# A change to a kernel

A Trainium2 kernel in raw Bass. Each change is traced through the code before it is run; then its result is given, and at the end why.

## The inputs

From the reference program:

~~~python
D_MODEL = 1024
BATCH = 1
SEQ = 2048
DEPTH = 1
DEC_BATCH = 8
DEC_SEQ = 16
PAST_LEN = 256
CHUNK = 64
LEFT_CHUNKS = 8
LEFT_CONTEXT = LEFT_CHUNKS * CHUNK
MIX_WIDTH = D_MODEL
HEAD_DIM = 64
ATT_WIDTH = MIX_WIDTH // 2
RWKV_WIDTH = MIX_WIDTH - ATT_WIDTH
ATT_HEADS = ATT_WIDTH // HEAD_DIM
RWKV_HEADS = RWKV_WIDTH // HEAD_DIM
MAX_REL_DIST = 128
DECAY_LORA = 64
ICLR_LORA = 64
RMS_EPS = 1e-6
GN_EPS = 64e-5
ATT_COLS = 4 * ATT_WIDTH
RWKV_SHIFT_COLS = 3 * RWKV_WIDTH + DECAY_LORA + ICLR_LORA
IN_COLS = ATT_COLS + RWKV_SHIFT_COLS + RWKV_WIDTH
kernel_name = 'hymba_chunkattn_rwkv7_stream_step'
F32 = jnp.float32
_drawn_inputs = setup_inputs
def setup_inputs(seed: int = 0) -> dict:
    key = jax.random.key(seed)
    ks = jax.random.split(key, 24)
    n = lambda i, shape: jax.random.normal(ks[i], shape, F32)
    win = min(LEFT_CONTEXT, PAST_LEN)
    return {
        'x_prompt': n(0, (BATCH, SEQ, D_MODEL)),
        'x_sample': n(1, (DEC_BATCH, DEC_SEQ, D_MODEL)),
        'cache_attn_k': n(2, (DEPTH, DEC_BATCH, ATT_HEADS, win, HEAD_DIM)),
        'cache_attn_v': n(3, (DEPTH, DEC_BATCH, ATT_HEADS, win, HEAD_DIM)),
        'state_rwkv_wkv': 0.1 * n(4, (DEPTH, DEC_BATCH, RWKV_HEADS, HEAD_DIM, HEAD_DIM)),
        'state_rwkv_shift': n(5, (DEPTH, DEC_BATCH, 1, RWKV_SHIFT_COLS)),
        'norm_gain': 1.0 + 0.05 * n(6, (DEPTH, D_MODEL)),
        'w_in': n(7, (DEPTH, D_MODEL, IN_COLS)) * D_MODEL ** -0.5,
        'q_norm_gain': 1.0 + 0.05 * n(8, (DEPTH, HEAD_DIM)),
        'k_norm_gain': 1.0 + 0.05 * n(9, (DEPTH, HEAD_DIM)),
        'rel_pos_bias': 0.1 * n(10, (DEPTH, ATT_HEADS, 2 * MAX_REL_DIST + 1)),
        'shift_mix': jax.random.uniform(ks[11], (DEPTH, RWKV_SHIFT_COLS), F32),
        'decay_base': jax.random.uniform(ks[12], (DEPTH, RWKV_WIDTH), F32, -6.0, -1.0),
        'decay_lora_up': 0.1 * n(13, (DEPTH, DECAY_LORA, RWKV_WIDTH)),
        'iclr_base': 0.1 * n(14, (DEPTH, RWKV_WIDTH)),
        'iclr_lora_up': n(15, (DEPTH, ICLR_LORA, RWKV_WIDTH)) * ICLR_LORA ** -0.5,
        'key_remove_scale': 0.85 + 0.05 * n(16, (DEPTH, RWKV_WIDTH)),
        'key_iclr_scale': 1.0 + 0.05 * n(17, (DEPTH, RWKV_WIDTH)),
        'bonus_scale': 0.1 * n(18, (DEPTH, RWKV_HEADS, HEAD_DIM)),
        'out_norm_gain': 1.0 + 0.05 * n(19, (DEPTH, RWKV_WIDTH)),
        'out_norm_bias': 0.01 * n(20, (DEPTH, RWKV_WIDTH)),
        'w_out': n(21, (DEPTH, MIX_WIDTH, D_MODEL)) * MIX_WIDTH ** -0.5,
    }
def setup_inputs(seed=0):
    import zlib
    import numpy as np
    out = dict(_drawn_inputs(seed))
    spreads = {}
    factors = {'q_norm_gain': 8.0, 'rel_pos_bias': 8.0, 'out_norm_gain': 3.085, 'out_norm_bias': 23.124}
    for name, (base, spread) in spreads.items():
        noise = np.random.default_rng([zlib.crc32(name.encode()), seed]).standard_normal(out[name].shape)
        drawn = base * np.exp(spread * noise) if base else spread * noise
        out[name] = __import__('jax').numpy.asarray(drawn.astype(out[name].dtype))
    for name, factor in factors.items():
        out[name] = (out[name] * factor).astype(out[name].dtype)
    return out
~~~

## The kernel

This version passes the check below. Parts that the changes do not touch are left out, as marked.

~~~python
import math
from contextlib import ExitStack
import concourse.bass as bass
from concourse import mybir
F32 = mybir.dt.float32
F32R = mybir.dt.float32r
ACT = mybir.ActivationFunctionType
ALU = mybir.AluOpType
AX_X = mybir.AxisListType.X
P = 128
D = 1024
KT = D // P
# ... lines 13 to 16 left out
TILES = 16
DEC = TILES
# ... lines 19 to 55 left out
SIZES = (4, 4, 3, 3, 3)
# ... lines 57 to 61 left out
        blocks, values = [(g, c, None) for c in range(XS_TILES)], [(g, None, a) for a in range(n)]
        at = 5 if g == 0 else 0
        units += blocks[:at]
        for i in range(n):
            units += [blocks[at + i], values[i]]
        units += blocks[at + n:]
    return units
SHIFT_UNITS = shift_units()
def shift_stores(j, before):
    return sum(q % 2 == j for q, (g, c, a) in enumerate(SHIFT_UNITS[:before]) if c is not None)
class Shared:
    def __init__(self, nc, ctx):
        self.nc = nc
        self.base = (nc.sbuf_base + 31) // 32 * 32
        ctx.enter_context(nc.sbuf_tensor("slab", [P, SHARED_W], F32))
        def sem(name):
            return ctx.enter_context(nc.semaphore("n_" + name))
# ... lines 79 to 84 stand in the diff
        self.out_w_loaded, self.out_w_hi, self.out_w_lo = [sem(f"out_w_loaded{i}") for i in range(4)], sem("out_w_hi"), sem("out_w_lo")
        self.g_loaded, self.o_loaded = [[sem(f"{n}{i}") for i in range(2)] for n in ("g_loaded", "o_loaded")]
        self.z_first_hi, self.z_first_lo = sem("z_first_hi"), sem("z_first_lo")
        self.silu_ready, self.z_ready = sem("silu_ready"), sem("z_ready")
        self.k_stored, self.v_stored, self.new_stored, self.att_stored = (sem(n + "_stored") for n in ("k", "v", "new", "att"))
        self.v_stored_by_token = sem("v_stored_by_token")
        self.xs_stored, self.shift_stored = [sem(f"xs_stored{i}") for i in range(2)], sem("shift_stored")
        self.o_stored, self.wkv_stored, self.y_stored = sem("o_stored"), sem("wkv_stored"), [sem(f"y_stored{i}") for i in range(2)]
        self.raw = [self.place(f"raw{i}", [P, KT, P], AT_RAW + i * D) for i in range(2)]
        self.shift_x = self.place("shift_x", [P, 4, KT, P], AT_XT)
        self.shift_w_first = [self.place("shift_w_" + n, [P, SHIFT_W0, KT, P], AT_W + i * SHIFT_W0 * D, F32R) for i, n in enumerate(("hi", "lo"))]
        self.shift_x_first = [self.place("shift_x_" + n, [P, KT, GT, P], AT_X + (2 * i + 1) * GT * D, F32R) for i, n in enumerate(("hi", "lo"))]
        self.xs = [self.place(f"xs{i}", [P, XS_TILES, P], w) for i, w in enumerate((AT_XS0, AT_XS1))]
        self.consts, self.params = self.place("consts", [P, CONST_W], AT_CONSTS), self.place("params", [P, PARAMS_W], AT_PARAMS)
        self.gate_w = [self.place("gate_w_" + n, [P, 2, KT, AW], AT_X + i * KT * D, F32R) for i, n in enumerate(("hi", "lo"))]
        self.gate_x = [self.place("gate_x_" + n, [P, KT, P], AT_GATE_X + i * D, F32R) for i, n in enumerate(("hi", "lo"))]
        self.out_w = [self.place("out_w_" + n, [P, KT, D], AT_X + i * KT * D, F32R) for i, n in enumerate(("hi", "lo"))]
# ... lines 102 to 108 left out
def attention_phase(nc, io, shared):
    with ExitStack() as ctx:
# ... lines 111 to 113 left out
        def sem(name):
            held.append(ctx.enter_context(nc.semaphore("a_" + name)))
            return held[-1]
        def bank(name, n=1):
            return ctx.enter_context(nc.psum_tensor("a_ps_" + name, [P, n * 512], F32))
        QKV = 3 * AW
# ... lines 120 to 143 left out
        w_raw = [words[:, i * QKV:(i + 1) * QKV] for words, n in ((stage, 3), (kT_words, 2), (v_words, 2)) for i in range(n)]
        RAWS = len(w_raw)
# ... lines 146 to 156 left out
        consts_loaded, bias_loaded, bias_less, bias_ready = sem("consts_loaded"), sem("bias_loaded"), sem("bias_less"), sem("bias_ready")
# ... lines 158 to 163 left out
        x_hi_ready, x_lo_ready = sem("x_hi_ready"), sem("x_lo_ready")
# ... lines 165 to 173 left out
        k_stored, v_stored, new_stored = shared.k_stored, shared.v_stored, shared.new_stored
# ... lines 175 to 184 left out
        def _(sp):
# ... lines 186 to 198 left out
            def load_w(k):
                wait(sp, w_lo_ready, k - RAWS + 1)
                sp.dma_start(w_raw[k % RAWS], io["w_in"][0, k * P:(k + 1) * P, 0:QKV]).then_inc(w_loaded[k % RAWS], 16)
# ... lines 202 to 204 left out
            def store_kv(t):
# ... lines 206 to 210 left out
                sp.dma_start(io["v_prompt_new"][0, 0, :, rows, :].rearrange("h s d -> s h d"),
                             v[:, t % RING, :].rearrange("p (h d) -> p h d", h=H)).then_inc(v_stored, 16)
# ... lines 213 to 215 left out
            def load_for_projection():
                sp.wait_ge(xT_stored, 16 * (TILES + 1))
                sp.dma_start(shared.raw[0][:].rearrange("p k n -> p (k n)"), io["w_shift"][0]).then_inc(shared.shift_w_loaded[0], 16)
                sp.wait_ge(x_sumsq, DEC + 1)
                sp.wait_ge(proj_ready, 3 * TILES)
# ... lines 221 to 224 left out
            sp.dma_start(consts[:], io["att_consts"]).then_inc(consts_loaded, 16)
# ... lines 226 to 246 left out
            for t in range(TILES):
# ... lines 248 to 269 left out
            store_o(TILES - 2)
            store_o(TILES - 1)
        @block.gpsimd
        def _(pool):
# ... lines 274 to 278 left out
            def split_lo(n):
                pool.wait_ge(x_hi_ready, n + 1)
                wait(pool, proj_ready, 3 * (n - 1))
                nc.gpsimd.tensor_tensor(x_lo[n % 2][:], xT[n % 3][:], x_hi[n % 2][:].bitcast(F32), ALU.subtract).then_inc(x_lo_ready, 1)
            def norm_x(n):
                pool.wait_ge(row_loaded, 16 * (n + 1))
                pool.wait_ge(x_lo_ready, n + 1)
# ... lines 286 to 297 left out
            pool.wait_ge(x_lo_ready, 1)
            split_lo(1)
            pool.wait_ge(consts_loaded, 16)
# ... lines 301 to 311 left out
            for t in range(TILES):
# ... lines 313 to 321 left out
        def _(act):
# ... lines 323 to 337 left out
            def split_w(k):
                act.wait_ge(w_loaded[k % RAWS], 16 * (k // RAWS + 1))
                nc.scalar.activation(w_hi[:, k, :], w_raw[k % RAWS], ACT.Copy, scale=gainT[:, k:k + 1]).then_inc(w_hi_ready, 1)
# ... lines 341 to 403 left out
            act.wait_ge(consts_loaded, 16)
# ... lines 405 to 418 left out
            for t in range(TILES):
# ... lines 420 to 455 left out
            read_pT(TILES - 1, NP - 1)
            for k in range(2, 4):
                split_shift_x(k)
            read_oT(TILES - 1)
        @block.vector
        def _(dve):
            def split_lo():
                dve.wait_ge(x_hi_ready, 1)
                nc.vector.tensor_tensor(x_lo[0][:], xT[0][:], x_hi[0][:].bitcast(F32), ALU.subtract).then_inc(x_lo_ready, 1)
            def split_w(k):
                dve.wait_ge(w_hi_ready, k + 1)
                nc.vector.scalar_tensor_tensor(out=w_lo[:, k, :], in0=w_raw[k % RAWS], scalar=gainT[:, k:k + 1], in1=w_hi[:, k, :].bitcast(F32),
# ... lines 468 to 513 left out
            dve.wait_ge(consts_loaded, 16)
# ... lines 515 to 520 left out
            for t in range(TILES):
# ... lines 522 to 534 left out
            normalise(TILES - 2)
            invert(TILES - 1)
            for k in range(4):
                split_shift_x(k)
            normalise(TILES - 1)
        @block.tensor
        def _(pe):
            def first_projection():
                pe.wait_ge(x_hi_ready, 1)
                pe.wait_ge(x_lo_ready, 1)
# ... lines 545 to 552 left out
            def projection(n):
                for g in range(3):
                    for k in range(KT):
                        for i, (a, w) in enumerate(((x_hi, w_hi), (x_hi, w_lo), (x_lo, w_hi))):
                            if k == 0 and i == 0:
                                if g == 0:
                                    pe.wait_ge(x_hi_ready, n + 1)
                                    pe.wait_ge(x_lo_ready, n + 1)
# ... lines 561 to 596 left out
            def turn_probs(t, c):
# ... lines 598 to 604 left out
                pe.wait_ge(new_biased, min(s + 2, NP * TILES))
# ... lines 606 to 621 left out
            def turn_o(t):
                pe.wait_ge(oT_ready, t + 1)
                pe.wait_ge(qkT_ready, min(2 * (t + 2), 2 * DEC) + 2)
                wait(pe, out_ready, t if t == TILES - 1 else 0)
# ... lines 626 to 637 left out
            for t in range(TILES):
# ... lines 639 to 663 left out
            weigh_values(TILES - 1, 2)
            turn_o(TILES - 2)
            turn_probs(TILES - 1, 3)
            weigh_values(TILES - 1, 3)
            turn_o(TILES - 1)
# ... lines 669 to 697 left out
def rwkv_projection_phase(nc, io, shared):
    with ExitStack() as ctx:
# ... lines 700 to 702 left out
        def sem(name):
            held.append(ctx.enter_context(nc.semaphore("j_" + name)))
            return held[-1]
# ... lines 706 to 722 left out
        w_raw, xT = shared.raw, shared.shift_x
        x_hi, x_lo = ([shared.shift_x_first[m], at(f"x_{n}1", [P, KT, GT, P], AT_X + 2 * m * GT * D, F32R)] for m, n in enumerate(("hi", "lo")))
        (gate_hi, gate_lo), (gate_x_hi, gate_x_lo) = shared.gate_w, shared.gate_x
        xs_first, r_consts, r_params = shared.xs, shared.consts, shared.params
# ... lines 727 to 733 left out
        x_hi_ready, x_lo_ready = shared.shift_x_hi, shared.shift_x_lo
# ... lines 735 to 737 left out
        v_copied, v_less, v_shared, v_mixed, v_stored = sem("v_copied"), sem("v_less"), sem("v_shared"), sem("v_mixed"), shared.v_stored_by_token
        GROUPS = len(SIZES) - 1
# ... lines 740 to 745 left out
        def prompt_cols(g):
            return (SIZES[g] - (g == GROUPS)) * P
# ... lines 748 to 768 left out
        def kept(eng):
            eng.wait_ge(shared.k_stored, 16 * 4)
            eng.wait_ge(shared.v_stored, 16 * 4)
            eng.wait_ge(shared.new_stored, 16 * 4)
        @block.sync
        def _(sp):
            def load_w(b):
                sp.dma_start(w_raw[b % 2][:].rearrange("p k n -> p (k n)"), io["w_shift"][W_ORDER[b]]).then_inc(w_loaded[b % 2], 16)
# ... lines 777 to 780 left out
            def load_gate_w(i):
                wait(sp, shared.gate_w_lo, i)
                sp.dma_start(w_raw[0][:].rearrange("p k n -> p (k n)"), io["w_gate"][i]).then_inc(shared.gate_w_loaded[i % 2], 16)
# ... lines 784 to 796 left out
            def store_v(t):
                sp.wait_ge(v_mixed, t + 1)
                for n in range(2):
                    tokens = slice(n * CH, (n + 1) * CH)
                    rows = v_raw[t % 2][tokens].rearrange("l (c g d) -> l c g d", g=2, d=HD)
                    for g in range(2):
                        sp.dma_start(io["v_tok"][t, g * CH:(g + 1) * CH, n * PAIRS * HD:(n + 1) * PAIRS * HD].rearrange("l (c d) -> l c d", d=HD),
                                     rows[:, :, g, :]).then_inc(v_stored, 16)
            sp.dma_start(shift_in[:], io["shift_in"]).then_inc(mix_loaded, 16)
            sp.wait_ge(v_zero, 1)
            sp.dma_start(io["v_raw"][0:1, :], v_prev[0:1, :]).then_inc(v_set_up, 16)
            sp.dma_start(io["v_raw_sample"][:, 0, :], io["shift_v"][1:1 + NS, :]).then_inc(v_set_up, 16)
            for b in range(2, SHIFT_TILES):
                sp.wait_ge(w_lo_ready, b - 1)
                if b == 6:
                    sp.wait_ge(shared.att_stored, 16 * TILES)
                load_w(b)
                if b == 3:
                    sp.wait_ge(x_lo_ready, KT)
                    load_x(1)
            sp.dma_start(v_share[:], io["shift_v"][0:1, :].broadcast_to([P, AW])).then_inc(mix_loaded, 16)
            for g in range(GROUPS + 1):
                for q, m, c, a, j, i in units(g):
                    if g == GROUPS and c == 0:
                        load_gate_w(1)
# ... lines 822 to 839 stand in the diff
                    sp.wait_ge(x_lo_ready, KT * (g + 2))
                    if g + 2 <= GROUPS:
                        load_x(g + 2)
                    if g == 1:
                        load_gate_w(0)
                        sp.dma_start(w_raw[1][:], io["xT"][0]).then_inc(shared.gate_x_loaded[0], 16)
                    if g == GROUPS - 1:
                        for j in range(2):
                            sp.wait_ge(stored[j], 16 * shift_stores(j, first_unit[1]))
                        load_xs(0)
            for j in range(2):
                sp.wait_ge(parted[j], mixes(len(SHIFT_UNITS) + j))
            sp.dma_start(io["shift_new"], last_cols[:]).then_inc(last_stored, 16)
            sp.wait_ge(v_raw_stored, 16 * (DEC + 1))
            sp.dma_start(io["shift_v_new"][0:1, :], io["v_raw"][TILES * P:TILES * P + 1, :]).then_inc(last_stored, 16)
            sp.dma_start(io["shift_v_new"][1:1 + NS, :], io["v_raw_sample"][:, SL, :]).then_inc(last_stored, 16)
        @block.gpsimd
# ... lines 857 to 875 left out
        def _(act):
            def split_w(b):
                act.wait_ge(w_loaded[b % 2], 16 * (b // 2 + 1))
                nc.scalar.activation(w_hi[W_ORDER[b]], w_raw[b % 2][:], ACT.Copy).then_inc(w_hi_ready, 1)
# ... lines 880 to 893 left out
            def split_gate_w(i):
                if i == 0:
                    for j in range(2):
                        act.wait_ge(projected[j], done(GROUPS - 1, j))
                act.wait_ge(shared.gate_w_loaded[i % 2], 16 * (i // 2 + 1))
                nc.scalar.activation(gate_hi[:, 0, 2 * i:2 * i + 2, :], w_raw[0][:].rearrange("p k n -> p (k n)").rearrange("p (k n) -> p k n", k=2),
                                     ACT.Copy).then_inc(shared.gate_w_hi, 1)
            def split_gate_x():
                act.wait_ge(shared.gate_x_loaded[0], 16)
                nc.scalar.activation(gate_x_hi[:], w_raw[1][:], ACT.Copy).then_inc(shared.gate_x_hi, 2)
# ... lines 904 to 910 left out
            for g in range(GROUPS + 1):
                for q, m, c, a, j, i in units(g):
# ... lines 913 to 916 left out
                    if a is not None:
                        t = tile_of(g, a)
                        if g == 0:
                            act.wait_ge(x_lo_ready, KT + 4 * (t % 2) + 4)
                        wait(act, v_stored, 64 * (t - 1))
                        nc.scalar.activation(v_raw[t % 2], ps[j][:], ACT.Copy).then_inc(v_copied, 1)
                    else:
# ... lines 924 to 933 left out
                        if g == GROUPS:
# ... lines 935 to 941 left out
                    if g < GROUPS:
                        for k in splits(g, m):
                            split_x(g + 1, k)
                    if g == GROUPS and m in GATE_AT:
                        split_gate_w(GATE_AT.index(m))
                    if g == GROUPS and m == 2:
# ... lines 948 to 950 left out
        def _(dve):
            def split_w(b):
                dve.wait_ge(w_hi_ready, b + 1)
                nc.vector.tensor_tensor(w_lo[W_ORDER[b]], w_raw[b % 2][:], w_hi[W_ORDER[b]].bitcast(F32), ALU.subtract).then_inc(w_lo_ready, 1)
            def split_x(g, k):
                n, hi = tiles_of(g), x_hi[g % 2]
                dve.wait_ge(x_hi_ready, KT * g + k + 1)
                nc.vector.tensor_tensor(x_lo[g % 2][:, k, 0:n, :], xT[:, 0:n, k, :], hi[:, k, 0:n, :].bitcast(F32),
                                        ALU.subtract).then_inc(x_lo_ready, 1)
            def split_gate_w(i):
                dve.wait_ge(shared.gate_w_hi, i + 1)
                nc.vector.tensor_tensor(gate_lo[:, 0, 2 * i:2 * i + 2, :], w_raw[0][:].rearrange("p k n -> p (k n)").rearrange("p (k n) -> p k n", k=2),
                                        gate_hi[:, 0, 2 * i:2 * i + 2, :].bitcast(F32), ALU.subtract).then_inc(shared.gate_w_lo, 1)
            def split_gate_x():
                dve.wait_ge(shared.gate_x_hi, 2)
                nc.vector.tensor_tensor(gate_x_lo[:], w_raw[1][:], gate_x_hi[:].bitcast(F32), ALU.subtract).then_inc(shared.gate_x_lo, 2)
# ... lines 967 to 971 left out
            for g in range(GROUPS + 1):
                for q, m, c, a, j, i in units(g):
# ... lines 974 to 976 left out
                    if c is not None:
# ... lines 978 to 982 left out
                        if g == GROUPS:
# ... lines 984 to 986 left out
                    if g < GROUPS:
                        for k in splits(g, m):
                            split_x(g + 1, k)
                    if g == GROUPS and m in GATE_AT:
                        split_gate_w(GATE_AT.index(m))
                    if g == GROUPS and m == 2:
                        split_gate_x()
        @block.tensor
        def _(pe):
            for g in range(GROUPS + 1):
                n = tiles_of(g)
                for q, m, c, a, j, i in units(g):
# ... lines 999 to 1005 left out
                    for k in range(KT):
                        if m == 0:
                            pe.wait_ge(x_lo_ready, KT * g + k + 1)
# ... lines 1009 to 1021 left out
    while any(a is not None for a in at):
        i = min((a, i) for i, a in enumerate(at) if a is not None)[1]
        at[i] = next(runs[i], None)
def rwkv_phase(nc, io, shared):
    with ExitStack() as ctx:
# ... lines 1027 to 1029 left out
        def sem(name):
            held.append(ctx.enter_context(nc.semaphore("r_" + name)))
            return held[-1]
# ... lines 1033 to 1124 left out
        params_loaded, xs_loaded, states_loaded = shared.params_loaded, shared.xs_loaded, sem("states_loaded")
        r_loaded, v_loaded = sems2("r_loaded"), sems2("v_loaded")
        gate_w_loaded, gate_x_loaded, gate_written, gate_copied = shared.gate_w_loaded, shared.gate_x_loaded, sem("gate_written"), sem("gate_copied")
        gate_stored, w_hi_ready, w_lo_ready, x_hi_ready, x_lo_ready = sems2("gate_stored"), shared.gate_w_hi, shared.gate_w_lo, shared.gate_x_hi, shared.gate_x_lo
# ... lines 1129 to 1167 left out
            return None
        def free_bank(t, name):
            earlier = job_before(t, name)
            if earlier:
                nc.tensor.wait_ge(job_read[earlier[0]], earlier[1] + 1)
            return ps_job[place(name)[0]], job_written[name]
        def written(eng, t, name):
            eng.wait_ge(job_written[name], t + 1)
            return ps_job[place(name)[0]], job_read[name]
        def was_written(eng, t, name):
            wait(eng, job_written[name], t)
        def was_read(eng, t, name):
            eng.wait_ge(job_read[name], t + 1)
        def need(eng, t, *names):
            for n in names:
                eng.wait_ge(ready[n], t + 1)
# ... lines 1184 to 1192 stand in the diff
        def out_bank(j):
            return ps_job[0] if j else ps_gate
        gate_blocks = [(j, slice(k, k + 2)) for j in range(2) for k in range(0, KT, 2)]
        def gate_block(ap):
            return ap.rearrange("p k n -> p (k n)").rearrange("p (k n) -> p k n", k=2)
        XS_STORES = [shift_stores(j, len(SHIFT_UNITS)) for j in range(2)]
        def nothing(t, u, mode):
            return iter(())
        def mode_of(t):
            return "s" if t == DEC else "p"
        AHEAD = 1
        LAST_TAIL = 34
        def later(run, by):
            for key in run:
                yield key + by
        def tiles(eng, front, back, mix=nothing, tail=nothing, gates=nothing, first_gates=nothing, out=nothing):
# ... lines 1209 to 1231 left out
        def arrived(eng, t, u):
            eng.wait_ge(xs_loaded[u], 8 * t + 16 - 8 * u)
        def v_arrived(eng, t, u):
            eng.wait_ge(v_loaded[u], 48 * (t // 2 + 1))
        def r_arrived(eng, t, u):
            wait(eng, r_loaded[u], 8 * t - 8 * u)
        ctx.callback(clear_semaphores, nc, held)
        block = ctx.enter_context(nc.Block())
        @block.sync
        def _(sp):
            def load_xs(t, u, part, loaded):
                sp.dma_start(xs[u][:, part, :], io["xs_T"][part, :, t * P:(t + 1) * P].rearrange("c p n -> p c n")).then_inc(loaded[u], 16)
            def load_gate_w(i):
                sp.dma_start(x_raw[i % 2][:].rearrange("p k n -> p (k n)"), io["w_gate"][i]).then_inc(gate_w_loaded[i % 2], 16)
            def load_gate_x(t):
                sp.dma_start(x_raw[t % 2][:], io["xT"][t]).then_inc(gate_x_loaded[t % 2], 16)
# ... lines 1248 to 1255 stand in the diff
            load_gate_w(last_w)
            sp.wait_ge(w_lo_ready, last_w + 1)
            load_gate_x(1)
            sp.dma_start(states[:], io["state_in"]).then_inc(states_loaded, 16)
            def store_gates(t, j):
                sp.wait_ge(gate_copied, 2 * t + 1 + j)
                sp.dma_start(io["gates"][t * P:(t + 1) * P, j * AW:(j + 1) * AW], gate_out[j][:]).then_inc(gate_stored[j], 16)
# ... lines 1263 to 1269 stand in the diff
            def load_go(n, gate_loaded, att_loaded):
                rows, b = slice(n * P, (n + 1) * P), n % 2
                sp.dma_start(z_gate[b][:].rearrange("p g n -> p (g n)"), io["gates"][rows, :]).then_inc(gate_loaded, 16)
                sp.dma_start(z_att[b][:, 0, :], io["o_att"][rows, :]).then_inc(att_loaded, 16)
                sp.dma_start(z_att[b][:, 1, :], io["o_rwkv"][rows, :]).then_inc(att_loaded, 16)
            def load_x_half(n, j):
                sp.dma_start(gate_out[j][:], rows_of(io["x_prompt"], D)[n * P:(n + 1) * P, OUT_X[j]]).then_inc(x_half_loaded[j], 16)
            def store_y(n, j):
                sp.wait_ge(y_added, 2 * n + j + 1)
                sp.dma_start(rows_of(io["y_prompt"], D)[n * P:(n + 1) * P, OUT_X[j]], gate_out[j][:]).then_inc(y_stored[j], 16)
            def first_out():
                for name in ("B1", "K1", "bonus", "kk_sum"):
                    was_written(sp, DEC + 1, name)
                for j in range(2):
                    sp.wait_ge(gate_stored[j], 16 * 4)
                sp.wait_ge(o_stored, 64 * 4)
                for n in range(2):
                    load_go(n, go_loaded[n], go_loaded[n])
            def gates(t, u, mode):
                if t == DEC:
                    yield 0.5
                    sp.wait_ge(x_lo_ready, 2 * (DEC + 1))
                    load_out_w(0)
                    load_out_w(1)
                for j in range(2):
# ... lines 1295 to 1299 left out
                    if j == 0 and t < DEC:
                        sp.wait_ge(x_lo_ready, 2 * t)
# ... lines 1302 to 1332 left out
            def front(t, u, mode):
# ... lines 1334 to 1336 left out
                sp.wait_ge(shared.v_stored_by_token, 64 * (TILES + 1))
# ... lines 1338 to 1347 left out
            def back(t, u, mode):
                if mode == "s":
                    yield 20
                    sp.wait_ge(state_ready, NCH * TILES)
                    sp.dma_start(io["wkv_prompt_new"], state[:]).then_inc(stored, 16)
                    for n in range(NCH):
                        yield 45 + n
                        sp.wait_ge(dec_state, n + 1)
                        now = slice(n * NB, (n + 1) * NB)
                        sp.dma_start(io["wkv_sample_new"][:, :, now, :].rearrange("p c b d -> p c (b d)"),
                                     states[:, :, now, :].rearrange("p c b d -> p c (b d)")).then_inc(stored, 16)
            tiles(sp, front, back, mix, tail, gates, first_gates, out)
            for j in range(2):
                sp.wait_ge(gate_stored[j], 16 * (TILES + 1))
            sp.wait_ge(o_stored, 64 * TILES)
        @block.gpsimd
        def _(pool):
            nc.gpsimd.memset(g_run[:], 1.0).then_inc(set_up, 1)
# ... lines 1366 to 1374 stand in the diff
                past(pool, t, "kk_hi", "kk_sq", "kk_n")
                nc.gpsimd.tensor_tensor(c4(kk[:]), xs[u][:, 4:8], spread(param("key_remove_scale"), P), ALU.mult).then_inc(ready["kk"], 1)
                yield 21.6
                need(pool, t, "kk", "acc")
                past(pool, t, "kk_lo")
                nc.gpsimd.tensor_tensor(kk_sq[:], kk[:], kk[:], ALU.mult).then_inc(ready["kk_sq"], 1)
            def front(t, u, mode):
                yield 0
                need(pool, t, "fac")
                past(pool, t, "kt", "rkr")
                nc.gpsimd.tensor_tensor(c4(kmod[:]), xs[u][:, 4:8], c4(fac[:]), ALU.mult).then_inc(ready["kmod"], 1)
                yield 2
                was_written(pool, t, "bonus")
                r_arrived(pool, t, u)
                nc.gpsimd.tensor_tensor(c4(rk[:]), xs[u][:, 0:4], spread(param("bonus_scale"), P), ALU.mult).then_inc(ready["rk"], 1)
                yield 3
                need(pool, t, "rk", "kmod")
                nc.gpsimd.tensor_tensor(rk[:], rk[:], kmod[:], ALU.mult).then_inc(ready["rkr"], 1)
                yield 7
                need(pool, t, "kk_n")
# ... lines 1395 to 1400 stand in the diff
            def back(t, u, mode):
                if mode == "s":
                    streams = const("stream_of").rearrange("p (o b q) -> p o b q", o=1, q=1).broadcast_to([P, PAIRS, NB, HD])
                    def of_streams(x, n):
                        return x[:, units_of(n), :].rearrange("p m (o d) -> p m o d", o=1).broadcast_to([P, PAIRS, NB, HD])
                    for n in range(NCH):
                        yield (17, 28.2)[n]
                        pool.wait_ge(z_ready, LP * (t - 1) + LP)
                        wait(pool, dec_written, n)
                        v_arrived(pool, t, u)
                        nc.gpsimd.tensor_tensor(v_of, of_streams(v_swap[u], n), streams, ALU.mult).then_inc(v_masked, 1)
                        if n == 1:
                            yield 30
                            was_read(pool, t, "bonus")
                            nc.gpsimd.tensor_tensor(w_mat, v_tok[u][:], spread(bonus[u][:], HD), ALU.mult).then_inc(ready["v_bonus"], 1)
                            need(pool, t, "v_bonus")
# ... lines 1417 to 1446 left out
            def split_x(t):
                for i in range(2):
                    ks = slice(4 * i, 4 * i + 4)
                    pool.wait_ge(x_hi_ready, 2 * t + i + 1)
                    nc.gpsimd.tensor_tensor(x_lo[:, ks, :], x_raw[t % 2][:, ks, :], x_hi[:, ks, :].bitcast(F32), ALU.subtract).then_inc(x_lo_ready, 1)
# ... lines 1452 to 1463 left out
        def _(act):
# ... lines 1465 to 1551 left out
                act.wait_ge(gate_written, 2 * t + 1 + j)
                wait(act, gate_stored[j], 16 * t)
                nc.scalar.activation(gate_out[j][:], ps_gate[:], ACT.Copy).then_inc(gate_copied, 1)
            def gates(t, u, mode):
                for j in range(2):
                    yield (12.4, 32.5)[j]
                    copy_gates(t, j)
                if t < DEC:
                    yield 32.6
                    split_x(t + 1)
            def first_gates(t, u, mode):
                for i in range(4 + 2 * t, 6 + 2 * t):
                    yield GATE_W_AT[t][i % 2]
                    j, ks = gate_blocks[i]
                    act.wait_ge(gate_w_loaded[i % 2], 16 * (i // 2 + 1))
                    nc.scalar.activation(w_hi[:, j, ks, :], gate_block(x_raw[i % 2][:]), ACT.Copy).then_inc(w_hi_ready, 1)
                    if i == 6:
# ... lines 1569 to 1575 stand in the diff
                act.wait_ge(loaded, 48 if loaded is go_loaded[n % 2] else 16)
                nc.scalar.activation(z_gate[n % 2][:], z_gate[n % 2][:], ACT.Silu).then_inc(opened, 1)
            def out(t, u, mode):
                def split_w(k):
                    if k == 0:
                        act.wait_ge(gate_written, 2 * (DEC + 1))
                    act.wait_ge(shared.out_w_loaded[k % 4], 16 * (k // 4 + 1))
                    nc.scalar.activation(out_hi[:, k, :], out_raw[k % 4][:].rearrange("p k n -> p (k n)"), ACT.Copy).then_inc(shared.out_w_hi, 1)
                def round_z(n, i):
                    act.wait_ge(z_turned, 2 * n + i + 1)
                    nc.scalar.activation(z_hi[n][:, 4 * i:4 * i + 4, :].rearrange("p k n -> p (k n)"), ps_job[i][:], ACT.Copy).then_inc(z_hi_ready, 1)
                yield 0.2
                split_w(0)
                open_gates(0, go_loaded[0], z_opened)
                split_w(1)
                yield 3.3
                open_gates(1, go_loaded[1], z_opened)
# ... lines 1593 to 1601 left out
                for i in range(2):
                    round_z(1, i)
                yield 22
                for n in range(2):
                    open_gates(2 + n, shared.g_loaded[n], shared.silu_ready)
                act.preload_act_table_set(ACT_TABLES)
                for i in range(2):
                    yield 31.6 + 2 * i
                    act.wait_ge(y_summed, 2)
                    act.wait_ge(z_turned, 5 + i)
                    nc.scalar.activation(x_hi[:, 4 * i:4 * i + 4, :].rearrange("p k n -> p (k n)"), ps_job[1][:], ACT.Copy).then_inc(shared.z_first_hi, 1)
                for j in range(2):
                    yield 50 + j
                    act.wait_ge(y_added, 2 + j + 1)
                    act.dma_start(rows_of(io["y_prompt"], D)[P:2 * P, OUT_X[j]], gate_out[j][:]).then_inc(y_stored[j], 16)
            tiles(act, front, back, mix, tail, gates, first_gates, out)
# ... lines 1618 to 1623 stand in the diff
                was_read(dve, t, "decay")
                past(dve, t, "g_run", "inv_g")
                nc.vector.tensor_tensor_scan(acc[:], const("run", mode), sig[:], 0.0, ALU.mult, ALU.add).then_inc(ready["acc"], 1)
                yield 21
                was_read(dve, t, "iclr")
                past(dve, t, "kmod")
                for c in range(PAIRS):
                    last = nc.vector.tensor_scalar(fac[:, pair_cols(c)], a_gate[:, pair_cols(c)], param("key_iclr_scale")[:, c:c + 1],
                                                   kiclr_rest[:, c:c + 1], ALU.mult, ALU.add)
                last.then_inc(ready["fac"], 1)
                yield 23
                need(dve, t, "kk_hi", "kk_sq")
                was_written(dve, t, "kk_sum")
                nc.vector.tensor_tensor(kk_lo[:], kk_sq[:], kk_hi[:].bitcast(F32), ALU.subtract).then_inc(ready["kk_lo"], 1)
                yield 32.45
                ps, read = written(dve, t, "kk_sum")
# ... lines 1640 to 1744 left out
            def tail(t, u, mode):
# ... lines 1746 to 1760 left out
                    nc.vector.tensor_tensor(halves[0], halves[1], gain, ALU.mult).then_inc(ready["y_gained"], 1)
                yield 7.7
                need(dve, t, "y_sq")
                nc.vector.tensor_reduce(y_var, heads(y_sq[:]), AX_X, ALU.add).then_inc(ready["y_var"], 1)
                if mode == "s":
                    yield 8.8
                    need(dve, t, "y_rstd", "y_gained", "y_sq")
                    nc.vector.tensor_tensor(heads(y_tok[:]), rhs[:], spread(y_rstd, HD), ALU.mult).then_inc(ready["y_scaled"], 1)
                    need(dve, t, "y_scaled")
                    dve.wait_ge(ready["y_based"], TILES + 1)
                    nc.vector.tensor_tensor(y_tok[:], y_tok[:], w_temp[:], ALU.add).then_inc(ready["out"], 1)
            def first_gates(t, u, mode):
                for i in range(4 + 2 * t, 6 + 2 * t):
                    yield GATE_W_AT[t][i % 2] + 1
                    j, ks = gate_blocks[i]
                    dve.wait_ge(w_hi_ready, i + 1)
# ... lines 1777 to 1783 stand in the diff
                dve.wait_ge(y_summed, 2 * n + j + 1)
                dve.wait_ge(x_half_loaded[j], 16 * (n + 1))
                nc.vector.tensor_tensor(gate_out[j][:], gate_out[j][:], out_bank(j)[:], ALU.add).then_inc(y_added, 1)
            def out(t, u, mode):
                def split_w(k):
                    dve.wait_ge(shared.out_w_hi, k + 1)
                    nc.vector.tensor_tensor(out_lo[:, k, :], out_raw[k % 4][:].rearrange("p k n -> p (k n)"), out_hi[:, k, :].bitcast(F32),
                                            ALU.subtract).then_inc(shared.out_w_lo, 1)
                def gate(n, out, opened, done):
                    dve.wait_ge(opened, n % 2 + 1)
                    nc.vector.tensor_tensor(out[:], z_att[n % 2][:], z_gate[n % 2][:], ALU.mult).then_inc(done, 1)
                def split_z(n, i):
                    dve.wait_ge(z_hi_ready, 2 * n + i + 1)
                    nc.vector.tensor_tensor(z_lo[n][:, 4 * i:4 * i + 4, :].rearrange("p k n -> p (k n)"), ps_job[i][:],
                                            z_hi[n][:, 4 * i:4 * i + 4, :].rearrange("p k n -> p (k n)").bitcast(F32), ALU.subtract).then_inc(z_lo_ready, 1)
                yield 1.3
# ... lines 1800 to 1829 left out
            tiles(dve, front, back, mix, tail, first_gates=first_gates, out=out)
            add_x(1, 1)
        @block.tensor
        def _(pe):
            all_units = [(n, c) for n in range(NCH) for c in range(PAIRS)]
            def turn_two(t, name, src, name_swap, src_swap):
                ps, done = free_bank(t, name)
                ps_swap, done_swap = free_bank(t, name_swap)
                for n, c in all_units:
                    for g in range(2):
                        last = nc.tensor.matmul(ps[half(g), cols(n, c)], src[half(g), c, chunk(n)], ident[half(g), half(g)],
                                                start=True, stop=True)
                    for g in range(2):
                        last_swap = nc.tensor.matmul(ps_swap[half(1 - g), cols(n, c)], src_swap[half(g), c, chunk(n)], ident[half(g), half(g)],
                                                     start=True, stop=True)
                last.then_inc(done, 1)
                last_swap.then_inc(done_swap, 1)
# ... lines 1847 to 1853 stand in the diff
                ps_i, done_i = free_bank(t, "iclr")
                for c in range(PAIRS):
                    last_d = nc.tensor.matmul(ps_d[:, pair_cols(c)], lora_w[0:HD, pair_cols(c)], th[:], start=True, stop=True)
                    last_i = nc.tensor.matmul(ps_i[:, pair_cols(c)], lora_w[HD:P, pair_cols(c)], xs[u][HD:P, CT - 1, :], start=True, stop=True)
                last_d.then_inc(done_d, 1)
                last_i.then_inc(done_i, 1)
                yield 30.05
                pe.wait_ge(head_sums_ready, 1)
                need(pe, t, "kk_hi", "kk_lo")
                ps, done = free_bank(t, "kk_sum")
                nc.tensor.matmul(ps[:], head_sums[:], kk_hi[:], start=True, stop=False)
# ... lines 1865 to 1870 stand in the diff
                    for g in range(2):
                        last = nc.tensor.matmul(ps[half(g), 2 * unit(n, c):2 * unit(n, c) + 2], c4(rk[:])[half(g), c, chunk(n)],
                                                const("head_ones")[half(g), g * HD:g * HD + 2], start=True, stop=True)
                last.then_inc(done, 1)
                yield 21.8
                need(pe, t, "kt", "bt")
                turn_two(t, "b_tok", c4(bt[:]), "k_tok", c4(kt[:]))
                need(pe, t, "ahat", "rhat")
                for n in range(NCH):
                    yield GRAM_AT[n]
                    ps_b, done_b = free_bank(t, f"B{n}")
                    ps_k, done_k = free_bank(t, f"K{n}")
                    for c in range(PAIRS):
                        for g in range(2):
                            last_b = nc.tensor.matmul(ps_b[half(g), pair_cols(c)], c4(bt[:])[half(g), c, chunk(n)],
                                                      ar[u][half(g), c, n].rearrange("p k l -> p (k l)"), start=True, stop=True)
# ... lines 1887 to 1891 left out
            def back(t, u, mode):
# ... lines 1893 to 1948 left out
                def solve(n):
                    for c in range(PAIRS):
                        if n == 0:
                            value(0, 1, c, ps_rhs)
                        elif mode == "p":
# ... lines 1954 to 2020 left out
            def gate_products(t, j, b):
                for i in range(4 * b, 4 * b + 4):
                    k, m = divmod(i, 3)
                    if i == 0:
                        pe.wait_ge(x_lo_ready, 2 * t + 1)
                        wait(pe, gate_copied, 2 * t + j)
                    if i == 12:
                        pe.wait_ge(x_lo_ready, 2 * t + 2)
# ... lines 2029 to 2039 left out
            def first_gates(t, u, mode):
                for b, key in FIRST_GATES[t]:
# ... lines 2042 to 2093 left out
def output_phase(nc, io, shared):
    with ExitStack() as ctx:
        def sb(name, shape, dt=F32):
            return ctx.enter_context(nc.sbuf_tensor("o_" + name, shape, dt))
        def sem(name):
            return ctx.enter_context(nc.semaphore("o_" + name))
# ... lines 2100 to 2144 left out
        def _(sp):
            def load_go(n):
# ... lines 2147 to 2149 left out
                if n == LAST:
                    sp.wait_ge(shared.o_stored, 64 * (TILES + 1))
# ... lines 2152 to 2203 left out
            sp.wait_ge(shared.v_stored, 16 * 4)
# ... lines 2205 to 2373 left out
_OUTS = [("y_prompt", (1, TILES * P, D)), ("y_sample", (NS, SL, D)),
# ... lines 2375 to 2378 left out
_SCRATCH = [("xT", (TILES + 1, P, KT, P)), ("rstd", (TILES + 1, P)), ("o_att", ((TILES + 1) * P, AW)), ("o_rwkv", ((TILES + 1) * P, AW)),
            ("gates", ((TILES + 1) * P, D)), ("xs_T", (XS_TILES, P, (TILES + 1) * P)),
            ("v_raw", (1 + TILES * P, AW)), ("v_raw_sample", (NS, 1 + SL, AW)), ("v_tok", (TILES + 1, P, AW)), ("qT_new", (P, PAIRS, P)), ("kT_new", (P, PAIRS, P)), ("v_new", (P, AW)), ("k_new", (P, AW))]
def program(nc, io):
    with ExitStack() as ctx:
        shared = Shared(nc, ctx)
# ... lines 2385 to 2388 left out
def laid_out(inputs):
# ... lines 2390 to 2398 left out
    out = {"params": [by_channel(n) for n in ("decay_base", "iclr_base", "key_remove_scale", "key_iclr_scale")],
           "w_shift": blocks(w[:, 4 * AW:4 * AW + SHIFT_COLS], P),
           "w_gate": np.concatenate([g.reshape(KT // 2, 2, P, AW).transpose(0, 2, 1, 3).reshape(KT // 2, P, 2 * AW) for g in gate_cols]),
# ... lines 2402 to 2415 left out
    out["x_T"] = x.reshape(TILES + 1, P, KT, P).transpose(0, 3, 2, 1)
# ... lines 2417 to 2424 left out
    out["shape_consts"] = np.concatenate(list(shape_constants().values()), 1)
# ... lines 2426 to 2442 left out
    arrays, io = {}, {}
# ... lines 2444 to 2446 left out
        io[name] = nc.dram_tensor(f"in_{name}", a.shape, F32, kind="ExternalInput").ap()
    for name, a in laid_out({n: _np.asarray(a) for n, a in inputs.items()}).items():
        arrays[f"in_{name}"] = a
        io[name] = nc.dram_tensor(f"in_{name}", a.shape, F32, kind="ExternalInput").ap()
    for name, shape in _OUTS:
        io[name] = nc.dram_tensor(f"out_{name}", shape, F32, kind="ExternalOutput").ap()
    for name, shape in _SCRATCH:
        io[name] = nc.dram_tensor(f"scratch_{name}", shape, F32, kind="Internal").ap()
# ... lines 2455 to 2457 left out
~~~

## The check

Each version is built for the chip and then run in the instruction-level simulator with its race detector on. The run must end, and the outputs must be finite and agree with the reference within bounds. A version can fail by a data race, a semaphore race, a deadlock, NaN or inf, wrong values, a read of memory that it has not written, or a refusal by the build. The simulator fills memory that was never written with NaN and refuses most reads of bytes that still belong to an earlier tile.

## Change 1, to the kernel above

~~~diff
--- before.py
+++ after.py
@@ -79,6 +79,7 @@
         self.shift_w_hi, self.shift_w_lo, self.shift_x_hi, self.shift_x_lo = (sem("shift_" + n) for n in ("w_hi", "w_lo", "x_hi", "x_lo"))
         self.shift_w_loaded, self.shift_x_loaded = [sem(f"shift_w_loaded{i}") for i in range(2)], sem("shift_x_loaded")
         self.xs_loaded, self.params_loaded = [sem(f"xs_loaded{i}") for i in range(2)], sem("params_loaded")
+        self.consts_loaded = sem("consts_loaded")
         self.gate_w_loaded, self.gate_x_loaded = [[sem(f"{n}{i}") for i in range(2)] for n in ("gate_w_loaded", "gate_x_loaded")]
         self.gate_w_hi, self.gate_w_lo = sem("gate_w_hi"), sem("gate_w_lo")
         self.gate_x_hi, self.gate_x_lo = sem("gate_x_hi"), sem("gate_x_lo")
@@ -822,18 +823,25 @@
                     if g == GROUPS and c == 1:
                         sp.wait_ge(projected[j], i + 1)
                         load_xs(1)
+                        store_v(TILES - 2)
                     if a is not None:
                         t = tile_of(g, a)
                         turn_rows(t)
-                        store_v(t)
-                        if t == DEC:
-                            sp.wait_ge(v_stored, 64 * (DEC + 1))
-                            sp.dma_start(r_consts[:], io["shape_consts"]).then_inc(shared.params_loaded, 16)
+                        if g < GROUPS:
+                            store_v(t)
+                        elif a == 1:
+                            load_gate_w(2)
+                            store_v(t)
                     if g == GROUPS and c == 4:
                         sp.wait_ge(projected[j], i + 1)
                         sp.dma_start(r_params[:], io["params"]).then_inc(shared.params_loaded, 16)
-                    if g == GROUPS and c in (2, 3, 5):
-                        load_gate_w({2: 2, 3: 3, 5: 4}[c])
+                        load_gate_w(3)
+                        store_v(DEC)
+                        sp.wait_ge(shared.gate_x_lo, 2)
+                        sp.dma_start(w_raw[1][:].rearrange("p k n -> p (k n)"), io["w_gate"][5]).then_inc(shared.gate_w_loaded[1], 16)
+                        load_gate_w(4)
+                        sp.wait_ge(v_stored, 64 * (DEC + 1))
+                        sp.dma_start(r_consts[:], io["shape_consts"]).then_inc(shared.consts_loaded, 16)
                 if g == 0:
                     sp.wait_ge(w_lo_ready, SHIFT_TILES)
                 if g < GROUPS:
@@ -1184,9 +1192,9 @@
         def past(eng, t, *names):
             for n in names:
                 wait(eng, ready[n], t)
-        FIRST_GATES = ([(0, 10), (1, 17), (2, 18), (3, 19), (4, 33)],
-                       [(5, 10), (6, 10.5), (7, 12), (8, 13), (9, 19), (10, 20), (11, 21)])
-        GATE_W_AT = ((22.5, 24), (10.2, 14.5))
+        FIRST_GATES = ([(0, 10), (1, 17), (2, 18), (3, 19), (4, 29)],
+                       [(5, 10), (6, 10.5), (7, 12), (8, 13), (9, 24.5), (10, 27), (11, 28.5)])
+        GATE_W_AT = ((13, 14), (10.2, 14.5))
         OUT_AT = (6.4, 8.4, 10.4, 12, 13, 14, 15, 16, 17, 18, 19, 20, 22, 24, 25, 25.5, 28.5, 30, 33, 34, 36, 37, 38, 39)
         NEXT_TURN_AT = (17, 19)
         OUT_X = tuple(slice(j * 512, (j + 1) * 512) for j in range(2))
@@ -1248,8 +1256,6 @@
             last_w = len(gate_blocks) - 1
             for j in range(2):
                 sp.wait_ge(shared.xs_stored[j], 16 * XS_STORES[j])
-            sp.wait_ge(x_lo_ready, 2)
-            load_gate_w(last_w - 2)
             sp.wait_ge(w_lo_ready, last_w - 2)
             load_gate_w(last_w - 1)
             sp.wait_ge(w_lo_ready, last_w - 1)
@@ -1263,7 +1269,7 @@
             def first_gates(t, u, mode):
                 if t == 1:
                     for j in range(2):
-                        yield (12, 24)[j]
+                        yield (12, 30)[j]
                         store_gates(0, j)
             def load_out_w(k):
                 sp.dma_start(out_raw[k % 4][:].rearrange("p k n -> p (k n)"), io["w_out"][0, k * P:(k + 1) * P, :]).then_inc(shared.out_w_loaded[k % 4], 16)
@@ -1366,9 +1372,10 @@
             nc.gpsimd.memset(state[:], 0.0).then_inc(set_up, 1)
             nc.gpsimd.memset(gn_eps, GN_EPS).then_inc(set_up, 1)
             nc.gpsimd.memset(ln_back, 8 * 0.6931471805599453).then_inc(set_up, 1)
-            pool.wait_ge(params_loaded, 32)
+            pool.wait_ge(params_loaded, 16)
             nc.gpsimd.tensor_scalar(kiclr_rest[:], param("key_iclr_scale"), -1.0, 1.0, ALU.mult, ALU.add).then_inc(set_up, 1)
             pool.wait_ge(set_up, 5)
+            consts_loaded = shared.consts_loaded
             def mix(t, u, mode):
                 yield 16.4
                 arrived(pool, t, u)
@@ -1395,6 +1402,7 @@
                 past(pool, t, "bt")
                 nc.gpsimd.tensor_tensor(bmul[:], kk_n[:], a_gate[:], ALU.mult).then_inc(ready["bmul"], 1)
                 yield 30.3
+                pool.wait_ge(consts_loaded, 16)
                 was_read(pool, t, "B0")
                 was_read(pool, t, "B1")
                 nc.gpsimd.tensor_tensor(bm[u][:, :, 0, :], bm[u][:, :, 0, :], repeated(const("eye"), UNITS), ALU.add).then_inc(ready["a_eye"], 1)
@@ -1569,7 +1577,7 @@
                         yield 11
                         copy_gates(0, 0)
                 if t == 1:
-                    yield 23
+                    yield 28.9
                     copy_gates(0, 1)
                     split_x(1)
             def open_gates(n, loaded, opened):
@@ -1618,6 +1626,7 @@
         @block.vector
         def _(dve):
             dve.wait_ge(set_up, 5)
+            dve.wait_ge(shared.consts_loaded, 16)
             nc.vector.tensor_copy(head_sums[:], const("head_ones")).then_inc(head_sums_ready, 1)
             def mix(t, u, mode):
                 yield 20.4
@@ -1777,7 +1786,7 @@
                     nc.vector.tensor_tensor(w_lo[:, j, ks, :], gate_block(x_raw[i % 2][:]), w_hi[:, j, ks, :].bitcast(F32),
                                             ALU.subtract).then_inc(w_lo_ready, 1)
                 if t == 1:
-                    yield 24.6
+                    yield 29.9
                     dve.wait_ge(x_hi_ready, 4)
                     nc.vector.tensor_tensor(x_lo[:], x_raw[1][:], x_hi[:].bitcast(F32), ALU.subtract).then_inc(x_lo_ready, 2)
             def add_x(n, j):
@@ -1847,7 +1856,7 @@
             def mix(t, u, mode):
                 yield 15.5
                 if t == 0:
-                    pe.wait_ge(params_loaded, 32)
+                    pe.wait_ge(params_loaded, 16)
                     pe.wait_ge(set_up, 5)
                 need(pe, t, "tanh")
                 ps_d, done_d = free_bank(t, "decay")
@@ -1865,6 +1874,7 @@
                 nc.tensor.matmul(ps[:], head_sums[:], kk_lo[:], start=False, stop=True).then_inc(done, 1)
             def front(t, u, mode):
                 yield 11.5
+                pe.wait_ge(shared.consts_loaded, 16)
                 need(pe, t, "rkr")
                 ps, done = free_bank(t, "bonus")
                 for n, c in all_units:
~~~

### Trace

1. The diff, hunk by hunk.
- Hunk 1: new semaphore `shared.consts_loaded`.
- Hunk 2 (projection phase, SP, last group g = GROUPS = 4): `store_v(TILES - 2)` moves to c == 1; `store_v(15)` follows `load_gate_w(2)` at a == 1; at c == 4 come `load_gate_w(3)`, `store_v(DEC)`, a new load of `w_gate[5]` into `w_raw[1]` on `gate_w_loaded[1]`, `load_gate_w(4)`, and the `r_consts` load, now on `consts_loaded`.
- Hunk 3: order keys `FIRST_GATES`, `GATE_W_AT`.
- Hunk 4: removes `sp.wait_ge(x_lo_ready, 2)` and `load_gate_w(5)` from the rwkv phase.
- Hunk 5: SP key of `store_gates(0, 1)` 24 to 30.
- Hunk 6: Pool waits `params_loaded` 16 instead of 32.
- Hunk 7: Pool waits `consts_loaded` 16 before `const("eye")`.
- Hunk 8: ACT key 23 to 28.9.
- Hunk 9: DVE waits `consts_loaded` 16.
- Hunk 10: DVE key 24.6 to 29.9.
- Hunk 11: PE waits `params_loaded` 16.
- Hunk 12: PE waits `consts_loaded` 16 in `front`.

2. Unit order of the last group. SIZES[4] = 3, and tiles 0..13 fill groups 0..3, so a = 0, 1, 2 are t = 14, 15, 16. With `at = 0` the order is m0: c0, m1: a0, m2: c1, m3: a1, m4: c2, m5: a2, m6: c3, m7: c4, then the rest. New SP order: gate_w(1); turn_rows(14); load_xs(1), store_v(14); turn_rows(15), gate_w(2), store_v(15); turn_rows(16); at c4 the params load, gate_w(3), store_v(16), w_gate[5], gate_w(4), consts. Is a store lost or doubled? t = 0..13 are stored under `g < GROUPS`, and 14, 15, 16 once each: 17 stores of 4 DMAs, 17 × 64 = 1088 = 64 × (DEC + 1). The count matches the waits in both phases.

3. Can the delayed stores block the copies into `v_raw`? ACT's copy of t waits `wait(act, v_stored, 64 * (t - 1))`. For t = 16 (m5) that is 960, which needs store_v(14), issued at m2, ahead of turn_rows(16). For t = 15 it is 896, met by store_v(13). store_v(16) needs `v_mixed` 17, which follows turn_rows(16), already issued. No cycle forms here.

4. What do those `v_stored` waits count? Before the change SP issued turn_rows(t + 1) after store_v(t), and ACT's copy of t + 1 came first. Now store_v(15) waits for `v_mixed` 16 and `gate_w_lo` 2, behind turn_rows(15). ACT's wait for 960 sits at m5. If ACT reaches it while store_v(14) and store_v(15) are both in flight, increments of store 15 can fill the 960. Before the change the same overlap was possible: store_v(15) stood at m3, and ACT's wait stood at m5. The Trainium skill, DMA: Bandwidth & Descriptors, warns that two DMAs in flight on one semaphore can meet a wait early. Whether `turn_rows` separates the stores lies in lines left out; the relative order 14, turn_rows(15), 15, turn_rows(16), 16 is unchanged, so no new overlap is introduced on this semaphore.

5. `load_gate_w(i)` waits `gate_w_lo` i, which DVE's split i − 1 gives. Split i − 1 needs load i − 1, and split 0 also waits for `projected`. gate_w(2) moves from m4 to m3, gate_w(3) from m6 to m7, and gate_w(4) to m7. `GATE_AT` is left out. The risk is a split placed on ACT behind a unit that needs a later SP action. Split 3 needs load 3 at m7, which sits behind `sp.wait_ge(projected[j], i + 1)` for c4. If ACT splits block 3 at some m and PE's c4 needs ACT's evacuation of a unit after that m, the wait closes a cycle. PE's unit m7 reuses `ps[j]` of m5 or earlier, so a split 3 at m ≥ 6 does not block it; previously load 3 was issued at m6, which fits such a position. The printed lines show no cycle.

6. The new load into `w_raw[1]`. Previous contents are xT[0], read by ACT's `split_gate_x` and then DVE's. `sp.wait_ge(shared.gate_x_lo, 2)` follows DVE's read, which follows ACT's through `gate_x_hi` 2. The overwrite is ordered. The reader is rwkv `first_gates` i = 5, `x_raw[1]`, the same target as the removed load; shape [P, 1024] on both sides.

7. The semaphore of that load. `gate_w_loaded[1]` takes load 1 (to 16), load 3 (to 32), load 5 (to 48), load 7 (to 64). ACT waits `act.wait_ge(shared.gate_w_loaded[i % 2], 16 * (i // 2 + 1))`, which is 32 for i = 3. Before the change load 5 was issued after `load_gate_w(4)`, which waits `gate_w_lo` 4, so ACT had already passed its wait for 32. What now separates load 3 from load 5? SP issues load 3, then store_v(16) behind `v_mixed` 17, then `gate_x_lo` 2 (produced at m == 2, long past), then load 5. `load_gate_w(4)` with its wait for `gate_w_lo` 4 comes only after load 5. `v_mixed` 17 follows unit m5 and carries no order after load 3 unless split 3 stands before m5 on its engines, and step 5 showed that such a position would block PE. So load 3 and load 5 can be in flight together on one semaphore at value 16. The count 32 can be reached by load 3 alone, by load 5 alone, or by a mixture. The Trainium skill, DMA: Bandwidth & Descriptors, states that HWDGE completion is not FIFO per issuing engine and that only a DMA's full 16 says its data landed. The increments of load 5 are unordered with ACT's wait for 32: a semaphore race, and behind it ACT's read of `w_raw[0]` can precede the landing of block 3.

8. `gate_w_loaded[0]`: loads 2 and 4 are each behind `gate_w_lo` of the previous split, and load 6 waits `w_lo_ready` 5. These stay one at a time. Load 7 waits `w_lo_ready` 6, after ACT passed 48.

9. `params_loaded` now has one DMA, so 16 is exact for Pool and PE. `consts_loaded` has one DMA; DVE waits at its start, PE at `front` key 11.5, Pool at key 30.3. PE's `kk_sum` matmul reads `head_sums`, ordered by `head_sums_ready` after DVE's wait. ACT's uses of constants are left out.

10. The removed `x_lo_ready` 2 wait guarded `x_raw[1]`; the same wait now stands in step 6. The retimed keys keep the chain PE block 11 (28.5), `copy_gates(0, 1)` (28.9), DVE split (29.9), `store_gates(0, 1)` (30) in rising order, so they add no cycle.

11. Weighing. The counts and buffer orders close, apart from step 7. There the new increment on `gate_w_loaded[1]` has no order against the wait for 32, on every schedule, because no printed wait between load 3 and load 5 depends on load 3. A data race on `w_raw[0]` would be the consequence and ranks second, since the ambiguous wait comes before that read. The forecast is a semaphore race on `gate_w_loaded1`.

Verdict before the run: it fails with a semaphore race (chance of passing: 8 in 100).

### Result

The version failed with a semaphore race.

~~~text
SemaphoreRace: SP (I-6464) increments semaphore 112:n_gate_w_loaded1 from 32 to 48 and is not ordered after Activation (I-7112)'s wait for it >= 32, which can be met by SP (I-6457) (incremented it to 32) and also by this update: on hardware the wait may pass after either.
~~~

## Trying a fix

Step 7 found this fault: SP I-6464, the new `w_gate[5]` load, raises `n_gate_w_loaded1` from 32 to 48 unordered after ACT's I-7112 wait for 32, which I-6457, block 3, should meet. A repair must put block 3's `gate_w_lo` 4 before it; `load_gate_w(4)` already waits for that.

~~~diff
--- before.py
+++ after.py
@@ -838,7 +838,7 @@
                         load_gate_w(3)
                         store_v(DEC)
+                        load_gate_w(4)
                         sp.wait_ge(shared.gate_x_lo, 2)
                         sp.dma_start(w_raw[1][:].rearrange("p k n -> p (k n)"), io["w_gate"][5]).then_inc(shared.gate_w_loaded[1], 16)
-                        load_gate_w(4)
                         sp.wait_ge(v_stored, 64 * (DEC + 1))
                         sp.dma_start(r_consts[:], io["shape_consts"]).then_inc(shared.consts_loaded, 16)
~~~

`gate_w_lo` 4 comes from DVE's split of block 3, which follows ACT's wait for 32 through `gate_w_hi` 4, so load 5 is now ordered after that wait. Counts and targets stay the same, and SP met the same wait one load later already, so no new cycle appears. The residual risk is a second fault hidden behind the first, for example in the moved `store_v` calls or in left-out uses of the constants. Chance of passing: 84 in 100.

The patched version passed the check.

The run confirms that `load_gate_w(4)` ahead of load 5 closes the reported race and shows no second fault in the moved `store_v` calls or the constants; the patched version was not run on a chip. The patch cures the fault. The words that a repair must put `gate_w_lo` 4 before load 5 are too strict: a wait by SP until load 3's own increments have arrived, `gate_w_loaded[1]` at 32, would also make load 5 safe for ACT's wait. The patch gives up the overlap of load 5 with block 3's load and splits; the rest of the change stays. The retimed order keys ran only together, so none is proven alone.

## Why change 1 failed

The rule comes from the Trainium skill, DMA: Bandwidth & Descriptors: with two DMAs in flight on one semaphore, the later one's engine completions can fill the earlier one's count. A chip could therefore let ScalarE read `w_raw[0]` before block 3 has landed, depending on timing (not run). Before the change load 5 stood in the next phase, after `load_gate_w(4)`, whose wait protected it.

The trace in hindsight. Step 7 decided it; its counts 16, 32, 48, 64 hold. Its remark that step 5 showed an earlier split 3 to block PE goes too far, since step 5 only named that as a risk; the message does bear out that nothing orders load 5 after ACT's wait. Step 4's "the same overlap was possible" is not borne out: the kernel before the change passed the same race detector, so lines left out likely order store_v(15) after ACT's wait for 960 or after the increments that this wait counts. Its conclusion of no new overlap holds: store_v(14) moved from m1 to m2 and store_v(15) kept m3, and the patched version keeps these lines and passes. Steps 4, 5 and 9 rested partly on left-out lines (`turn_rows`, `GATE_AT`, ACT's uses of constants); the pass bears out that they hide no cycle or missing wait that the check finds.

To carry over. When a DMA is moved and shares a counting semaphore with an earlier DMA, check that a wait ahead of it depends on the consumer having passed its wait for the earlier count, or on the increments which that wait counts having arrived. Look at which wait gave that order in the old position.
